# A change to a kernel

A Trainium2 kernel in raw Bass. Each change is traced through the code before it is run; then its result is given, and at the end why.

## The inputs

From the reference program:

~~~python
D_MODEL = 1024
BATCH = 1
SEQ = 1024
DEPTH = 2
GRID_W = 64
HEAD_DIM = D_MODEL // 16
GROUP_W = 4 * HEAD_DIM
MIX_WIDTH = 4 * GROUP_W
N_HEADS_A = 4
N_KV_A = 2
GQA_GROUP = N_HEADS_A // N_KV_A
N_HEADS_B = 4
MLA_Q_RANK = 3 * HEAD_DIM
MLA_KV_RANK = 2 * HEAD_DIM
MLA_NOPE = HEAD_DIM
MLA_ROPE = HEAD_DIM // 2
MLA_V = HEAD_DIM
N_HEADS_C = 4
DIFF_QK = HEAD_DIM // 2
DIFF_V = HEAD_DIM
N_HEADS_D = 4
NA_ROWS_MAX = 8
NA_COLS = 16
D_FF = 4 * D_MODEL
Q_BLOCK = 128
ROPE_BASE = 10000.0
EPS = 1e-6
A_COLS = (N_HEADS_A + 2 * N_KV_A) * HEAD_DIM
B_COLS = MLA_Q_RANK + MLA_KV_RANK + MLA_ROPE
C_COLS = 3 * GROUP_W
D_COLS = 3 * GROUP_W
IN_COLS = A_COLS + B_COLS + C_COLS + D_COLS
SPLITS = (A_COLS, A_COLS + B_COLS, A_COLS + B_COLS + C_COLS)
kernel_name = 'hybrid_parallel_heads_encoder'
_drawn_inputs = setup_inputs
def setup_inputs(seed: int = 0) -> dict:
    key = jax.random.key(seed)
    ks = jax.random.split(key, 26)
    L = DEPTH
    def dense(k, fan_in, fan_out):
        return jax.random.normal(k, (L, fan_in, fan_out), jnp.float32) * fan_in ** -0.5
    def gain(k, dim):
        return 1.0 + 0.02 * jax.random.normal(k, (L, dim), jnp.float32)
    def small(k, shape, sc):
        return sc * jax.random.normal(k, shape, jnp.float32)
    return {
        'x': jax.random.normal(ks[0], (BATCH, SEQ, D_MODEL), jnp.float32),
        'norm_mix_pre': gain(ks[1], D_MODEL),
        'norm_mix_post': gain(ks[2], D_MODEL),
        'norm_mlp_pre': gain(ks[3], D_MODEL),
        'norm_mlp_post': gain(ks[4], D_MODEL),
        'w_in': dense(ks[5], D_MODEL, IN_COLS),
        'a_q_norm': gain(ks[6], HEAD_DIM),
        'a_k_norm': gain(ks[7], HEAD_DIM),
        'b_cq_norm': gain(ks[8], MLA_Q_RANK),
        'b_ckv_norm': gain(ks[9], MLA_KV_RANK),
        'b_w_uq': dense(ks[10], MLA_Q_RANK, N_HEADS_B * (MLA_NOPE + MLA_ROPE)),
        'b_w_ukv': dense(ks[11], MLA_KV_RANK, N_HEADS_B * (MLA_NOPE + MLA_V)),
        'c_lambda_q1': small(ks[12], (L, DIFF_QK), 0.1),
        'c_lambda_k1': small(ks[13], (L, DIFF_QK), 0.1),
        'c_lambda_q2': small(ks[14], (L, DIFF_QK), 0.1),
        'c_lambda_k2': small(ks[15], (L, DIFF_QK), 0.1),
        'd_rel_bias': small(ks[16], (L, N_HEADS_D, 2 * NA_ROWS_MAX - 1, 2 * NA_COLS - 1), 0.1),
        'g_out_a': gain(ks[17], GROUP_W),
        'g_out_b': gain(ks[18], GROUP_W),
        'g_out_c': gain(ks[19], DIFF_V),
        'g_out_d': gain(ks[20], GROUP_W),
        'w_out': dense(ks[21], MIX_WIDTH, D_MODEL),
        'w_up': dense(ks[22], D_MODEL, D_FF),
        'w_down': dense(ks[23], D_FF, D_MODEL),
    }
def setup_inputs(seed=0):
    import zlib
    import numpy as np
    out = dict(_drawn_inputs(seed))
    spreads = {}
    factors = {'norm_mix_post': 2.98,
     'norm_mlp_pre': 3.546,
     'norm_mlp_post': 3.646,
     'a_q_norm': 7.639,
     'a_k_norm': 7.103,
     'b_cq_norm': 8.0,
     'b_ckv_norm': 3.879,
     'c_lambda_q2': 3.657,
     'c_lambda_k2': 2.975,
     'g_out_a': 5.992,
     'g_out_b': 6.314,
     'g_out_c': 8.0,
     'g_out_d': 6.119}
    for name, (base, spread) in spreads.items():
        noise = np.random.default_rng([zlib.crc32(name.encode()), seed]).standard_normal(out[name].shape)
        drawn = base * np.exp(spread * noise) if base else spread * noise
        out[name] = __import__('jax').numpy.asarray(drawn.astype(out[name].dtype))
    for name, factor in factors.items():
        out[name] = (out[name] * factor).astype(out[name].dtype)
    return out
~~~

## The kernel

This version passes the check below. Parts that the changes do not touch are left out, as marked.

~~~python
from contextlib import ExitStack
import itertools
import math
import numpy as np
import concourse.bass as bass
from concourse import mybir
ALU = mybir.AluOpType
ACT = mybir.ActivationFunctionType
AX_X = mybir.AxisListType.X
F32 = mybir.dt.float32
F32R = mybir.dt.float32r
P = 128
SEQ, D, DEPTH = 1024, 1024, 2
NT = SEQ // P
KT = D // P
HALF = 512
HD = 64
GRID_W = 64
NHEAD = 4
B_Q, B_KV, B_ROPE = 3 * HD, 2 * HD, HD // 2
# ... lines 21 to 23 left out
D0 = C0 + 12 * HD
FF = 4 * D
NA_R, NA_C = 8, 16
REL_C = 2 * NA_C - 1
REL_R = 2 * NA_R - 1
# ... lines 29 to 31 left out
MIN_START = 3.0e38
REL_PAD = 256
REL_ROW = REL_N + 2 * REL_PAD
GRID_H = SEQ // GRID_W
STRIP = P // GRID_H
REL_SPAN = REL_ROW + REL_C * GRID_H
SLOPES = [2.0 ** (-8.0 * (h + 1) / NHEAD) for h in range(NHEAD)]
def shape_constants():
# ... lines 40 to 52 left out
    rows = m % P // STRIP
# ... lines 54 to 66 left out
    }
# ... lines 68 to 74 stand in the diff
        self.now, self.by_name = 0, {}
# ... lines 76 to 88 left out
    def take(self, name, shape, dt=F32):
        size = 4 * math.prod(shape[1:])
        for span in self.spans:
            if span[1] - span[0] >= size:
                at, span[0] = span[0], span[0] + -(-size // 32) * 32
                return self.nc.alloc_sbuf_tensor_at(name, shape, dt, offset=self.base + at)
        raise ValueError(f"no room for {name}")
def build(nc, a, out):
    with ExitStack() as ctx:
        S = Sems(ctx, nc)
# ... lines 99 to 112 left out
        h_hi = sb(ctx, "h_hi", [P, KT, SEQ], F32R)
        h_lo = sb(ctx, "h_lo", [P, KT, SEQ], F32R)
        SB_END = 224 * 1024 - 32
        BASE = -(-(SB_END - nc.sbuf_bytes_remaining) // 32) * 32
        TOP = (SB_END - BASE) / 1024
        def arena(*spans):
            return Arena(nc, BASE, *spans)
        rel_scratch = nc.dram_tensor("rel_scratch", (DEPTH, REL_ROW), F32).ap()
        rel_rows = nc.dram_tensor("rel_rows", (DEPTH, P, REL_SPAN), F32).ap()
        cd_qk = nc.dram_tensor("cd_qk", (8, 2, P, SEQ), F32R).ap()
        cd_v = nc.dram_tensor("cd_v", (NT, P, 2 * NHEAD, P), F32R).ap()
        c_mix = nc.dram_tensor("c_mix", (NHEAD, P, NT, HD), F32).ap()
        NPAIR = FF // (2 * P)
# ... lines 126 to 136 left out
        def columns(src):
            return src.rearrange("(k p) n -> p k n", p=P)
        def transposes(pe, dst, src_of, n=8):
# ... lines 140 to 156 left out
        A_FIRST = 6
# ... lines 158 to 163 left out
        def tokens(t):
            return slice(t % NT * P, (t % NT + 1) * P)
        def front_stage(w, vec, wa_h, wa_l, opening):
# ... lines 167 to 173 stand in the diff
                for j, m in enumerate((arena((48, 68)), arena((0, 20)))):
                    ops.append({"q_s": m.take(f"c_q_s{j}", [P, 2, SEQ], F32R), "k_s": m.take(f"c_k_s{j}", [P, 2, SEQ], F32R),
                                "v_s": m.take(f"c_v_s{j}", [P, NT, P], F32R)})
                slots = (arena((20, 28)), arena((28, 36)), arena((68, 76)))
                u_h = [m.take(f"w_h{j}", [P, KT, P], F32R) for j, m in enumerate(slots)]
                u_l = [m.take(f"w_l{j}", [P, KT, P], F32R) for j, m in enumerate(slots)]
                u_raw = arena((76, 80)).take("w_raw", [P, KT, P])
                distance = arena((36, 43.5)).take("distance", [P, 2 * SEQ - P])
                mix_c = arena((43.5, 47.5)).take("mix_c", [P, 2, NT, HD])
# ... lines 183 to 187 left out
                st = arena((132, 140))
                st_h = st.take("p_h", [P, SEQ], F32R)
                st_l = st.take("p_l", [P, SEQ], F32R)
# ... lines 191 to 203 left out
                wv_h = arena((104, 120)).take("w_row_h", [P, KT, HALF], F32R)
# ... lines 205 to 211 stand in the diff
                    x = [m.take(f"x_first{j}", [P, NT // 2, D]) for j, m in enumerate((arena((48, 64)), arena((120, 136))))]
                    junk = arena((64, 68)).take("junk_first", [P, D])
                    gain = arena((40, 44)).take("gain_first", [P, D])
                    hn = [arena(span).take(f"hn_first{j}", [P, D]) for j, span in enumerate(((44, 48), (88, 92)))]
# ... lines 216 to 222 left out
                def unit_out(u):
                    return pair_of_banks(u_ps, 2 * u) if u < 2 else pair_of_banks(t_ps, 0)
                def unit_scale(u):
                    return 1.0 if u % 2 else c_scale[:, u // 2:u // 2 + 1] if u < 4 else -HD ** -0.5
                def s_ps(r):
# ... lines 228 to 234 stand in the diff
                    return (slice(None), n // 2 % 2, slice(b * NT // 2, (b + 1) * NT // 2),
                            slice(n % 2 * P, (n % 2 + 1) * P))
# ... lines 237 to 247 stand in the diff
                    return a_raw[r // 3][:, r % 3, :]
                @block.sync
                def _(sp):
# ... lines 251 to 254 left out
                    def unit(u):
                        if u >= 1:
                            sp.wait_ge(S["w_lo"], u)
                        sp.dma_start(u_raw[:, :, :], columns(w[:, unit_col[u]:unit_col[u] + P])).then_inc(S["w_landed"], 16)
                    def spill_values(t):
                        sp.wait_ge(S["v_lo"], t + 1)
                        sp.dma_start(cd_v[t].bitcast(F32), vt[:, t % 2].bitcast(F32)).then_inc(S[f"v_spilled{t % 2}"], 16)
                    def spill_half(u, j):
                        for part, src in enumerate((st_h, st_l)):
                            sp.dma_start(cd_qk[u, part][:, half(j)].bitcast(F32), src[:, half(j)].bitcast(F32)) \
                                .then_inc(S[f"spilled{j}"], 16)
# ... lines 266 to 268 left out
                            spill_half(u, j)
# ... lines 270 to 296 stand in the diff
                            if t == 0:
# ... lines 298 to 329 left out
                    for t in range(NT):
# ... lines 331 to 333 left out
                        if t == 4:
                            unit(2)
                    if opening:
                        spread_biases()
# ... lines 338 to 374 stand in the diff
                        clear_last(pool)
# ... lines 376 to 397 left out
                    def unit_weight_low(u):
                        pool.wait_ge(S["w_hi"], u + 1)
                        nc.gpsimd.tensor_tensor(u_l[u % 3][:, :, :], u_raw[:, :, :], u_h[u % 3][:, :, :], ALU.subtract) \
                            .then_inc(S["w_lo"], 1)
# ... lines 402 to 407 left out
                    for n in range(N_ALL):
# ... lines 409 to 413 left out
                        nc.gpsimd.tensor_tensor(first[:, n % 3, :], first[:, n % 3, :], second[:, n % 2, :],
# ... lines 415 to 422 stand in the diff
                @block.tensor
                def _(pe):
                    def row_product(i, k):
                        for x_, wt in ((h_hi, wv_h), (h_hi, wv_l), (h_lo, wv_h)):
# ... lines 427 to 429 left out
                        if k == KT - 1:
                            last.then_inc(S["row_done"], 1)
# ... lines 432 to 462 left out
                    for u in range(LEAD):
                        pe.wait_ge(S["w_lo"], u + 1)
                        if u < 2:
                            pe.wait_ge(S["row_taken"], NT - 2 + 2 * u)
                        for k in range(KT):
                            last = part_products(unit_out(u), u_h[u % 3][:, k, :], u_l[u % 3][:, k, :], h_hi[:, k, :],
                                                 h_lo[:, k, :], k == 0, k == KT - 1)
                        last.then_inc(S["gemm_done"], 1)
                    def fill(i, lo, hi):
# ... lines 472 to 483 stand in the diff
                    def scores(n, r):
# ... lines 485 to 489 left out
                        if t == 0 and r == 0:
                            pe.wait_ge(S[f"head_landed{h % 2}"], 16 * 9 * (h // 2 + 1))
                        for at in (0, HALF):
                            last = nc.tensor.matmul(s_ps(r)[:, at:at + HALF], ops[h % 2]["q_s"][:, r, tokens(t)],
                                                    ops[h % 2]["k_s"][:, r, at:at + HALF], start=True, stop=True)
                        last.then_inc(S["scores_done"], 1)
                    def turn(n, b):
                        if b == 0:
                            pe.wait_ge(S["combined"], n + 1)
                        if n == 0:
                            pe.wait_ge(S["lo_done"], LEAD)
                        else:
                            pe.wait_ge(S["pt_lo"], 2 * n + b - 1)
                        transposes(pe, t_ps[:, b, :], lambda k: first[:, n % 3, (4 * b + k) * P:(4 * b + k + 1) * P], 4) \
                            .then_inc(S["ptr_done"], 1)
# ... lines 505 to 511 stand in the diff
# ... lines 512 to 514 left out
                        if part == 1:
                            last.then_inc(S["pv_done"], 1)
                    def finish(g):
                        pe.wait_ge(S["ot_done"], g + 1)
# ... lines 519 to 527 stand in the diff
                        if 0 <= n - TURN_LAG < N_ALL:
# ... lines 529 to 540 left out
                def _(act):
                    def row_high(r):
# ... lines 543 to 546 left out
                        nc.scalar.activation(wv_h[:, r, :], row_source(r), ACT.Copy).then_inc(S["row_hi"], 1)
                    def a_row_high(r):
# ... lines 549 to 555 stand in the diff
                        act.wait_ge(S["row_done"], t + 1)
                        if t >= 2:
                            act.wait_ge(S[f"v_spilled{t % 2}"], 16 * (t // 2))
# ... lines 559 to 561 left out
                    def unit_weight_high(u):
                        if u >= 3:
                            act.wait_ge(S["gemm_done"], min(u - 2, LEAD))
                        if u >= 3 + LEAD:
                            act.wait_ge(S["fill_done"], 2 * (u - 2 - LEAD))
                        act.wait_ge(S["w_landed"], 16 * (u + 1))
                        nc.scalar.activation(u_h[u % 3][:, :, :], u_raw[:, :, :], ACT.Copy).then_inc(S["w_hi"], 1)
                    def unit_high(u):
# ... lines 570 to 575 left out
                        else:
                            for j in range(2):
                                act.wait_ge(S[f"spilled{j}"], 32 * u)
                        nc.scalar.activation(st_h[:, :], unit_out(u), ACT.Copy, scale=unit_scale(u)).then_inc(S["hi_done"], 1)
                    def fill_high(i):
# ... lines 581 to 587 stand in the diff
                        nc.scalar.activation(junk[:, :], x[t // 4][:, t % 4, :], ACT.Square,
# ... lines 589 to 669 left out
                    for n in range(N_ALL + VALUE_LAG):
# ... lines 671 to 678 left out
                        if n + 1 < N_ALL:
                            exponential(n + 1, 1)
# ... lines 681 to 688 stand in the diff
                        if n == N_ALL + 1:
                            a_row_high(0)
                        if n == N_ALL + 2:
                            for r in range(1, A_FIRST):
                                a_row_high(r)
                @block.vector
                def _(dve):
# ... lines 696 to 700 left out
                    def value_low(t):
# ... lines 702 to 705 left out
                        dve.sem_inc(S["row_taken"], 1)
                    def low_part(dst, src, hi, u):
                        if u % 2:
                            return nc.vector.tensor_tensor(dst, src, hi, ALU.subtract)
                        return nc.vector.scalar_tensor_tensor(out=dst, in0=src, scalar=unit_scale(u), in1=hi,
                                                              op0=ALU.mult, op1=ALU.subtract)
                    def unit_low(u):
                        dve.wait_ge(S["hi_done"], u + 1)
# ... lines 714 to 720 stand in the diff
                        if t >= 2:
# ... lines 722 to 725 left out
                    def h_low(t):
                        dve.wait_ge(S["h_hi_done"], t + 1)
                        nc.vector.tensor_tensor(h_lo[:, :, tokens(t)], by_feature(x_turned(t)),
                                                h_hi[:, :, tokens(t)], ALU.subtract).then_inc(S["h_lo_done"], 1)
# ... lines 730 to 744 left out
                    def maximum(n, r):
# ... lines 746 to 748 left out
                        nc.vector.tensor_tensor_reduce(out=s_ps(r), in0=s_ps(r),
                                                       in1=distance[:, (SEQ - P) - t * P:(SEQ - P) - t * P + SEQ],
                                                       scale=SLOPES[n // NT], scalar=MIN_START, op0=ALU.add, op1=ALU.min,
# ... lines 752 to 759 left out
                    def divide(g):
                        h = 2 * g // NT
# ... lines 762 to 768 stand in the diff
                    if opening:
# ... lines 770 to 773 left out
                    for j in range(2):
                        nc.vector.tensor_tensor_reduce(out=lj[:, j, :], in0=lv[:, 2 * j, :], in1=lv[:, 2 * j + 1, :],
                                                       scale=1.0, scalar=0.0, op0=ALU.mult, op1=ALU.add,
# ... lines 777 to 802 left out
        def rows_stage(w, vec, wq, wkv, A, B, w1_h, w1_l):
            q4, half = HD // 4, B_ROPE // 2
            NA, NB, QK = 8 * HD, B_Q + B_KV + B_ROPE, HD + B_ROPE
            R0, R1 = HD, HD + B_ROPE
            w_rows = (P, HD, P)
            with ExitStack() as c, nc.Block() as block:
# ... lines 809 to 818 left out
                at = arena((104, 128))
# ... lines 820 to 838 left out
                g_b = bt.take("b_gain", [P, B_Q + B_KV])
# ... lines 840 to 846 stand in the diff
                row_col = (A0, B0)
# ... lines 848 to 855 left out
                def unit_out(u):
                    return u_ps[:, 2 * (u % 2):2 * (u % 2) + 2, :].rearrange("p a n -> p (a n)")
# ... lines 858 to 862 left out
                def _(sp):
                    def row(q):
                        part, k = row_of(q)
# ... lines 866 to 882 left out
                    for k, rows in enumerate(w_rows[0:2]):
                        q_rows = wq[k * P:k * P + rows]
                        nope = bw_raw[0:rows, k, 0:2, :].rearrange("p u (h d) -> p (u h) d", h=2)
                        rope = bw_raw[0:rows, k, 2, :].rearrange("p (e d) -> p e d", e=NHEAD)
                        swap = bw_raw[0:rows, k, 3, :].rearrange("p (e d) -> p e d", e=NHEAD)
                        sp.dma_start(nope, q_rows[:, :, 0:HD]).then_inc(S["copy_landed"], 16)
                        sp.dma_start(rope, q_rows[:, :, HD:QK]).then_inc(S["copy_landed"], 16)
                        sp.dma_start(swap[:, :, 0:half], q_rows[:, :, HD + half:QK]).then_inc(S["copy_landed"], 16)
                        sp.dma_start(swap[:, :, half:B_ROPE], q_rows[:, :, HD:HD + half]).then_inc(S["copy_landed"], 16)
                    for j in range(2):
# ... lines 893 to 904 stand in the diff
                            .then_inc(S["stack_landed"], 16)
                    sp.wait_ge(S["rope_lo"], 1)
                    for e in range(NHEAD):
                        for dst, part in ((B["q_h"], rope_h), (B["q_l"], rope_l)):
# ... lines 909 to 914 stand in the diff
                    def row_low(q):
                        part, k = row_of(q)
                        hi, lo = row_dst[part]
# ... lines 918 to 921 left out
                    for k, rows in enumerate(w_rows):
# ... lines 923 to 928 stand in the diff
                        hi, lo = row_dst[i // NT]
                        n = row_width[i // NT]
                        for x, wt in ((h_hi, hi), (h_hi, lo), (h_lo, hi)):
# ... lines 932 to 934 left out
                        if k == KT - 1:
                            last.then_inc(S["row_done"], 1)
# ... lines 937 to 947 left out
                    for k in range(KT):
                        if k >= A_FIRST:
                            pe.wait_ge(S["row_lo"], k - A_FIRST + 1)
                        row_product(0, k)
                        row_product(1, k)
                    for i in range(2, 2 * NT):
                        if i == NT:
                            pe.wait_ge(S["row_lo"], N_ROWS)
                        if i >= 4:
                            pe.wait_ge(S["row_taken"], i - 3)
# ... lines 958 to 964 stand in the diff
                            rows = w_rows[k]
                            last = part_products(dst, bw_h[0:rows, k, j, :], bw_l[0:rows, k, j, :],
                                                 b_h[0:rows, k, :], b_l[0:rows, k, :], k == 0, k == 1)
                        return last
                    def key_unit(j, dst):
                        return part_products(dst, bw_h[:, 2, j, :], bw_l[:, 2, j, :], b_h[:, 2, :], b_l[:, 2, :], True, True)
                    def value_tiles(g, dst):
                        wv_h, wv_l = (x[:, 2, 2:4, :].rearrange("p u d -> p (u d)") for x in (bw_h, bw_l))
                        for i in range(4):
                            out_cols = dst[:, i * 2 * P:(i + 1) * 2 * P]
                            for x, wt in ((b_h, wv_h), (b_h, wv_l), (b_l, wv_h)):
                                last = nc.tensor.matmul(out_cols, x[:, 2, tokens(4 * g + i)], wt,
                                                        start=(x is b_h and wt is wv_h), stop=(x is b_l))
                        return last
                    pe.wait_ge(S["bw_lo"], 3)
                    pe.wait_ge(S["back_lo"], 2 * NT)
# ... lines 981 to 994 stand in the diff
                        part, k = row_of(q)
                        act.wait_ge(S[f"row_landed{q % 2}"], 16 * (q // 2 + 1))
                        nc.scalar.activation(row_dst[part][0][:, k, :], row_source(q), ACT.Copy).then_inc(S["row_hi"], 1)
                    def a_square(t):
                        act.wait_ge(S["row_done"], t + 1)
# ... lines 1000 to 1039 left out
                    def query_high(e):
                        act.wait_ge(S["q_gemm"], e // 2 + 1)
                        nc.scalar.activation(B["q_h"][0:HD, e, :], t_ps[e % 2 * HD:(e % 2 + 1) * HD, e // 2, :], ACT.Copy,
                                             scale=QK ** -0.5).then_inc(S["q_hi"], 1)
                    def key_high(e):
                        act.wait_ge(S["kv_gemm"], e // 2 + 1)
                        nc.scalar.activation(B["k_h"][0:HD, e, :], unit_out(e // 2)[e % 2 * HD:(e % 2 + 1) * HD], ACT.Copy) \
                            .then_inc(S["k_hi"], 1)
                    def head_values_high(g):
                        act.wait_ge(S["tt_done"], g + 1)
                        nc.scalar.activation(head_values(g)[:, :, :, 0:HD], value_products(g), ACT.Copy) \
                            .then_inc(S["tt_hi"], 1)
# ... lines 1052 to 1062 left out
                    for t in range(NT):
                        b_square(t)
# ... lines 1065 to 1079 stand in the diff
                    def after(ins):
# ... lines 1081 to 1105 left out
                        nc.vector.tensor_tensor(A["v_s"][:, :, t, HD:P],
                                                u_ps[:, t % 4, 6 * HD:NA].rearrange("p (k d) -> p k d", k=2),
                                                A["v_s"][:, :, t, 0:HD], ALU.subtract)
# ... lines 1109 to 1137 left out
                            nc.vector.tensor_tensor(A["k_s"][HD:P, :, tokens(j)],
                                                    t_ps[HD:P, j % 2, HALF:6 * P].rearrange("p (h n) -> p h n", h=2),
                                                    A["k_s"][HD:P, :, tokens(j)], ALU.subtract).then_inc(S["back_lo"], 1)
# ... lines 1141 to 1162 left out
                        dve.sem_inc(S["row_taken"], 1)
                        nc.vector.tensor_tensor(xb[:, t % 2, B_Q:B_Q + B_ROPE], b_t1[:, :], b_t2[:, :], ALU.add) \
                            .then_inc(S["b_res"], 1)
                    def rope():
                        dve.wait_ge(S["table_landed"], 16 * 2 * NHEAD)
                        dve.wait_ge(S["rope_gemm"], 1)
                        counted(nc.vector.scalar_tensor_tensor(out=roped[:, :], in0=t_ps[:, 0, :], scalar=QK ** -0.5,
                                                               in1=cs[:, 0, :], op0=ALU.mult, op1=ALU.mult))
                        after(nc.vector.scalar_tensor_tensor(out=t_ps[:, 1, :], in0=t_ps[:, 1, :], scalar=QK ** -0.5,
                                                             in1=cs[:, 1, :], op0=ALU.mult, op1=ALU.mult))
                        nc.vector.tensor_tensor(roped[:, :], roped[:, :], t_ps[:, 1, :], ALU.add) \
                            .then_inc(S["rope_done"], 1)
                    def rope_low():
                        dve.wait_ge(S["rope_hi"], 1)
                        nc.vector.tensor_tensor(rope_l[:, :], roped[:, :], rope_h[:, :], ALU.subtract) \
                            .then_inc(S["rope_lo"], 1)
                    def query_low(e):
                        dve.wait_ge(S["q_hi"], e + 1)
                        nc.vector.scalar_tensor_tensor(out=B["q_l"][0:HD, e, :],
                                                       in0=t_ps[e % 2 * HD:(e % 2 + 1) * HD, e // 2, :], scalar=QK ** -0.5,
                                                       in1=B["q_h"][0:HD, e, :], op0=ALU.mult, op1=ALU.subtract) \
                            .then_inc(S["q_lo"], 1)
# ... lines 1185 to 1188 left out
                    def head_values_low(g):
                        dve.wait_ge(S["tt_hi"], g + 1)
                        nc.vector.tensor_tensor(head_values(g)[:, :, :, HD:P], value_products(g),
                                                head_values(g)[:, :, :, 0:HD], ALU.subtract).then_inc(S["tt_lo"], 1)
# ... lines 1193 to 1200 left out
                    for t in range(NT):
                        b_norm(t)
# ... lines 1203 to 1216 stand in the diff
            n_groups = n_all // 2
# ... lines 1218 to 1227 left out
            with ExitStack() as c, nc.Block() as block:
# ... lines 1229 to 1235 left out
                t_ps = ps(c, f"t_ps_{tag}", [P, 2, HALF])
# ... lines 1237 to 1561 left out
        for layer in range(DEPTH):
# ... lines 1563 to 1598 left out
            def fetch_sums(sp, steps, ahead_of):
                def load(j):
                    if j in ahead_of:
                        ahead_of[j](sp)
                    if j >= 2:
                        sp.wait_ge(S["sums_done"], j - 1)
                    m, c0 = steps[j] // 2, steps[j] % 2 * Q
                    raw, _ = sum_blocks(j)
                    for par in range(2):
                        rows = wd[(2 * m + par) * P:(2 * m + par + 1) * P, :].rearrange("p (h n) -> p h n", h=2)
                        sp.dma_start(raw[:, par], rows[:, :, c0:c0 + Q]).then_inc(S[f"sum_landed{j % 2}"], 16)
                def store(j):
                    sp.wait_ge(S["sums_done"], j + 1)
                    m, c0 = steps[j] // 2, steps[j] % 2 * Q
                    _, dst = sum_blocks(j)
                    for half in range(2):
                        sp.dma_start(down_sums[2 * half:2 * half + 2, m, :, c0:c0 + Q].rearrange("h p n -> p h n"),
                                     dst[:, half]).then_inc(S[f"sums_stored{j % 2}"], 16)
                load(0)
                for j in range(len(steps)):
                    if j + 1 < len(steps):
                        load(j + 1)
                    store(j)
                for b in range(2):
                    sp.wait_ge(S[f"sums_stored{b}"], 32 * ((len(steps) + 1 - b) // 2))
# ... lines 1624 to 1638 left out
            sum_steps = range(0, 2 * NPAIR)
            def fetch_d(sp):
# ... lines 1641 to 1650 left out
            def fetch_biases(sp):
                sp.wait_ge(S["scores_done"], (N_MAPS_A + 2) * NT)
                sp.dma_start(seen[:, :], a["seen"]).then_inc(S["const_landed"], 16)
                sp.wait_ge(rel_copied, 16 * DEPTH)
                for h in range(NHEAD):
                    for s in range(3):
                        at = REL_PAD + h * REL_R * REL_C + (NA_R - 1) * REL_C + NA_C - 1 + (s - 1) * STRIP
                        src = bass.AP(rel_rows.tensor, layer * (P * REL_SPAN) + at,
                                      [[REL_SPAN, P], [REL_C, GRID_H], [1, STRIP]])
# ... lines 1660 to 1668 stand in the diff
                pool.wait_ge(S["const_landed"], 16)
                pool.wait_ge(S["bias_landed"], 16 * 3 * NHEAD)
                for h in range(NHEAD):
# ... lines 1672 to 1682 left out
            def b_map(e):
                QK = HD + B_ROPE
# ... lines 1685 to 2539 left out
~~~

## The check

Each version is built for the chip and then run in the instruction-level simulator with its race detector on. The run must end, and the outputs must be finite and agree with the reference within bounds. A version can fail by a data race, a semaphore race, a deadlock, NaN or inf, wrong values, a read of memory that it has not written, or a refusal by the build. The simulator fills memory that was never written with NaN and refuses most reads of bytes that still belong to an earlier tile. The race detector takes semaphore waits and drains, with what follows from them, as order. Queue order serves between TensorE's matmuls and transposes, except in the row-tile case below; on another engine it does not order a compute instruction's write after an earlier compute instruction's read, whatever the distance. It also counts as data races, when nothing orders them, two engines on one PSUM bank and 32-partition quadrant, reads included; two matmuls from different row tiles of one tiling mode into one bank and quadrant; and two Pool instructions in which different Q7 cores both read or both write the same 16 partitions, the cores being counted from each operand's start partition. A wait on an engine's compute instruction covers its earlier compute instructions. Most reads of SBUF or PSUM bytes last written under another tensor's name are refused, padding included.

## Change 1, to the kernel above

~~~diff
--- before.py
+++ after.py
@@ -68,7 +68,7 @@
     return {k: np.ascontiguousarray(v, dtype=np.float32) for k, v in tables.items()}
 BANK = 76
 N_MAPS_A = 4
-SUMS_IN_A = 17
+SUMS_IN_A = 24
 class Sems:
     def __init__(self, ctx, nc):
         self.banks = [[ctx.enter_context(nc.semaphore(f"event{b}_{i}")) for i in range(BANK)] for b in range(2)]
@@ -167,7 +167,7 @@
             TURN_LAG, VALUE_LAG = 2, 4
             N_ALL = NHEAD * NT
             LEAD = 3
-            FILLS = 2 * (8 - LEAD)
+            UNITS = 7
             W = HD // 2
             with ExitStack() as c, nc.Block() as block:
                 ops = []
@@ -205,7 +205,7 @@
                 wv_l = arena((0, 16)).take("w_row_l", [P, KT, HALF], F32R)
                 v_raw = arena((36, 40)).take("w_row_raw", [P, 2, HALF])
                 vt = arena((80, 88)).take("v_out", [P, 2, 2 * NHEAD, P], F32R)
-                a_raw = [arena(span).take(f"a_row_raw{j}", [P, A_FIRST // 2, HALF]) for j, span in enumerate(((20, 26), (36, 42)))]
+                a_raw = [arena(span).take(f"a_row_raw{j}", [P, A_FIRST // 2, HALF]) for j, span in enumerate(((28, 34), (36, 42)))]
                 u_ps = ps(c, "u_ps_p", [P, 4, HALF])
                 t_ps = ps(c, "t_ps_p", [P, 4, HALF])
                 if opening:
@@ -228,7 +228,8 @@
                     return pair_of_banks(u_ps, 2 * r)
                 ot_ps = t_ps[:, 2, 0:2 * P]
                 o_ps = t_ps[:, 2, 2 * P:2 * P + 2 * HD].rearrange("p (t d) -> p t d", t=2)
-                fill_ps = t_ps[:, 3, :]
+                def fill_ps(i):
+                    return t_ps[:, 2 if i == 1 else 3, :]
                 def turned(b):
                     return t_ps[:, b, :].rearrange("p (k n) -> p k n", k=NT // 2)
                 def place(n, b):
@@ -237,11 +238,16 @@
                 def half(i):
                     return slice(i % 2 * HALF, (i % 2 + 1) * HALF)
                 def fill_part(n):
-                    i = 1 if n == 1 else n // 4 + 1 if n >= 4 and n % 4 == 0 else FILLS
-                    return (i, 0, 3 * KT) if i < FILLS else None
+                    if n < 2:
+                        return 2, 12 * n, 12 * n + 12
+                    if 4 <= n < 28 and (n - 4) % 6 < 5:
+                        at = (n - 4) % 6
+                        return (n - 4) // 6 + 3, 5 * at, min(5 * at + 5, 3 * KT)
+                    if n in (32, 33):
+                        return 7, 12 * (n - 32), 12 * (n - 31)
+                    return None
                 def fill_taken(n):
-                    i = 1 if n == 2 else n // 4 + 1 if n >= 5 and n % 4 == 1 else FILLS
-                    return i if i < FILLS else None
+                    return n if n in (1, 2) else (n - 9) // 6 + 3 if 4 <= n < 28 and n % 6 == 3 else 7 if n == 34 else None
                 def row_source(r):
                     return rows_first[:, r, :] if r < ROWS_FIRST else v_raw[:, r % 2, :]
                 def a_source(r):
@@ -270,27 +276,32 @@
                     def spill_fill(i):
                         sp.wait_ge(S["fill_lo"], i + 1)
                         spill_half(LEAD + i // 2, i % 2)
+                    def stack(h, name, u, order):
+                        for j in range(2):
+                            sp.wait_ge(S[f"spilled{j}"], 32 * (u + 1))
+                        rows = slice(h % 2 * HD, (h % 2 + 1) * HD)
+                        for r, is_lo in enumerate(order):
+                            sp.dma_start(ops[h % 2][name][r * W:(r + 1) * W, :, :].bitcast(F32),
+                                         cd_qk[u, is_lo][rows].rearrange("(m p) n -> p m n", m=2).bitcast(F32)) \
+                                .then_inc(S[f"head_landed{h % 2}"], 16)
+                    def load_queries(h):
+                        stack(h, "q_s", h // 2 * 2, (0, 0, 1, 1))
+                    def load_keys(h):
+                        stack(h, "k_s", h // 2 * 2 + 1, (0, 1, 0, 1))
+                    def load_values(h):
+                        for j in range(2):
+                            sp.wait_ge(S[f"v_spilled{j}"], 16 * (NT // 2))
+                        sp.dma_start(ops[h % 2]["v_s"][:, :, :].bitcast(F32),
+                                     cd_v[:, :, h, :].rearrange("t p d -> p t d").bitcast(F32)) \
+                            .then_inc(S[f"head_landed{h % 2}"], 16)
                     def load_head(h):
-                        units = 2 * (h // 2) + 2
-                        for j in range(2):
-                            sp.wait_ge(S[f"spilled{j}"], 32 * units)
-                            sp.wait_ge(S[f"v_spilled{j}"], 16 * (NT // 2))
-                        if h == 0:
-                            sp.wait_ge(S["row_done"], NT)
-                        if h >= 2:
-                            sp.wait_ge(S["pv_done"], NT // 2 * (h - 1))
-                        dst = ops[h % 2]
-                        rows = slice(h % 2 * HD, (h % 2 + 1) * HD)
-                        for u, name, order in ((units - 2, "q_s", (0, 0, 1, 1)), (units - 1, "k_s", (0, 1, 0, 1))):
-                            for r, is_lo in enumerate(order):
-                                sp.dma_start(dst[name][r * W:(r + 1) * W, :, :].bitcast(F32),
-                                             cd_qk[u, is_lo][rows].rearrange("(m p) n -> p m n", m=2).bitcast(F32)) \
-                                    .then_inc(S[f"head_landed{h % 2}"], 16)
-                        sp.dma_start(dst["v_s"][:, :, :].bitcast(F32), cd_v[:, :, h, :].rearrange("t p d -> p t d").bitcast(F32)) \
-                            .then_inc(S[f"head_landed{h % 2}"], 16)
+                        sp.wait_ge(S["pv_done"], NT // 2 * (h - 1))
+                        load_queries(h)
+                        load_keys(h)
+                        load_values(h)
                     def spill_mix(h):
                         sp.wait_ge(S["pair_done"], NT // 2 * (h + 1))
-                        sp.dma_start(c_mix[h], mix_c[:, h % 2]).then_inc(S["c_spilled"], 16)
+                        sp.dma_start(c_mix[h], mix_c[:, h % 2]).then_inc(S[f"c_spilled{h % 2}"], 16)
                     def load_x():
                         for t in range(NT):
                             sp.dma_start(x[t // 4][:, t % 4, :], strip(a["x"], t)).then_inc(S[f"x_landed{t}"], 16)
@@ -338,37 +349,40 @@
                         sp.wait_ge(x_copied, 16 * NT)
                     unit(3)
                     spill_unit(0)
+                    sp.wait_ge(S["row_done"], NT)
+                    load_queries(0)
+                    load_values(0)
                     unit(4)
                     spill_unit(1)
-                    load_head(0)
-                    load_head(1)
+                    load_keys(0)
                     unit(5)
+                    load_queries(1)
+                    load_keys(1)
+                    load_values(1)
                     spill_unit(2)
                     spill_fill(0)
                     unit(6)
                     spill_fill(1)
-                    unit(7)
                     spill_fill(2)
+                    spill_fill(3)
                     load_head(2)
                     spill_mix(0)
-                    spill_fill(3)
                     spill_fill(4)
                     load_head(3)
                     spill_mix(1)
                     spill_fill(5)
                     spill_fill(6)
                     spill_mix(2)
-                    spill_fill(7)
                     sp.wait_ge(S["max_done"], 2 * N_ALL)
-                    sp.wait_ge(S["fill_done"], 8)
+                    sp.wait_ge(S["fill_done"], 4)
                     for r in range(A_FIRST):
                         sp.dma_start(a_source(r), w[r * P:(r + 1) * P, A0:A0 + 8 * HD]).then_inc(S[f"a_row_landed{r // 2}"], 16)
-                    spill_fill(8)
-                    spill_fill(9)
+                    spill_fill(7)
                     spill_mix(3)
                     for j in range(2):
-                        sp.wait_ge(S[f"spilled{j}"], 32 * 8)
-                    sp.wait_ge(S["c_spilled"], 16 * NHEAD)
+                        sp.wait_ge(S[f"spilled{j}"], 32 * UNITS)
+                    for j in range(2):
+                        sp.wait_ge(S[f"c_spilled{j}"], 16 * NHEAD // 2)
                 @block.gpsimd
                 def _(pool):
                     if not opening:
@@ -415,8 +429,6 @@
                                                 ALU.add).then_inc(S["combined"], 1)
                         if n == 4:
                             unit_weight_low(6)
-                        if n == 12:
-                            unit_weight_low(7)
                     for r in range(A_FIRST):
                         a_row_low(r)
                     pool.wait_ge(S["row_lo"], KT + A_FIRST)
@@ -472,12 +484,12 @@
                         u = LEAD + i // 2
                         if lo == 0:
                             pe.wait_ge(S["w_lo"], u + 1)
-                            if i >= 1:
-                                pe.wait_ge(S["fill_lo"], i)
+                            if i >= 2:
+                                pe.wait_ge(S["fill_lo"], 1 if i == 2 else i)
                         for at in range(lo, hi):
                             k, j = at // 3, at % 3
                             wt, x_ = ((u_h, h_hi), (u_h, h_lo), (u_l, h_hi))[j]
-                            last = nc.tensor.matmul(fill_ps, wt[u % 3][:, k, :], x_[:, k, half(i)], start=(at == 0),
+                            last = nc.tensor.matmul(fill_ps(i), wt[u % 3][:, k, :], x_[:, k, half(i)], start=(at == 0),
                                                     stop=(at == 3 * KT - 1))
                         if hi == 3 * KT:
                             last.then_inc(S["fill_done"], 1)
@@ -505,7 +517,9 @@
                     def values(g, part):
                         if part == 0:
                             pe.wait_ge(S["pt_lo"], 4 * g + 4)
-                            if g >= 1:
+                            if g == 0:
+                                pe.wait_ge(S["fill_lo"], 2)
+                            else:
                                 pe.wait_ge(S["pair_done"], g)
                         v = ops[2 * g // NT % 2]["v_s"]
                         for k in range(4 * part, 4 * part + 4):
@@ -519,9 +533,10 @@
                         for j in range(2):
                             last = nc.tensor.matmul(o_ps[:, j, :], ot[:, j * P:(j + 1) * P], fold[:, :], start=True, stop=True)
                         last.then_inc(S["o_done"], 1)
+                    fill(0, 0, 3 * KT)
                     scores(0, 0)
                     scores(0, 1)
-                    fill(0, 0, 3 * KT)
+                    fill(1, 0, 3 * KT)
                     for n in range(N_ALL + VALUE_LAG + 1):
                         if n + 1 < N_ALL:
                             scores(n + 1, 0)
@@ -549,7 +564,7 @@
                         if r == 0:
                             act.wait_ge(S["pv_done"], 3 * NT // 2)
                             act.wait_ge(S["fill_done"], 6)
-                            act.wait_ge(S["w_lo"], 8)
+                            act.wait_ge(S["w_lo"], UNITS)
                         act.wait_ge(S[f"a_row_landed{r // 2}"], 32)
                         nc.scalar.activation(wa_h[:, r, :], a_source(r), ACT.Copy).then_inc(S["row_hi"], 1)
                     def value_high(t):
@@ -581,7 +596,7 @@
                         u = LEAD + i // 2
                         act.wait_ge(S["fill_done"], i + 1)
                         act.wait_ge(S[f"spilled{i % 2}"], 32 * u)
-                        nc.scalar.activation(st_h[:, half(i)], fill_ps, ACT.Copy, scale=unit_scale(u)) \
+                        nc.scalar.activation(st_h[:, half(i)], fill_ps(i), ACT.Copy, scale=unit_scale(u)) \
                             .then_inc(S["fill_hi"], 1)
                     def x_square(t):
                         act.wait_ge(S[f"x_landed{t}"], 16)
@@ -681,8 +696,6 @@
                             scale_sum(n + 1)
                         if n == 4:
                             unit_weight_high(6)
-                        if n == 12:
-                            unit_weight_high(7)
                         s = n - VALUE_LAG
                         if s >= 1 and s % 2 == 1:
                             lift(s // 2)
@@ -714,7 +727,7 @@
                         low_part(st_l[:, :], unit_out(u), st_h[:, :], u).then_inc(S["lo_done"], 1)
                     def fill_low(i):
                         dve.wait_ge(S["fill_hi"], i + 1)
-                        low_part(st_l[:, half(i)], fill_ps, st_h[:, half(i)], LEAD + i // 2).then_inc(S["fill_lo"], 1)
+                        low_part(st_l[:, half(i)], fill_ps(i), st_h[:, half(i)], LEAD + i // 2).then_inc(S["fill_lo"], 1)
                     def x_norm(t):
                         dve.wait_ge(S["x_rooted"], t + 1)
                         after(nc.vector.reciprocal(stat[:, t:t + 1], stat[:, t:t + 1]))
@@ -762,7 +775,7 @@
                         dve.wait_ge(S["o_done"], g + 1)
                         dve.wait_ge(S["ratio_done"], 2 * g + 2)
                         if h >= 2 and 2 * g % NT == 0:
-                            dve.wait_ge(S["c_spilled"], 16 * (h - 1))
+                            dve.wait_ge(S[f"c_spilled{h % 2}"], 16 * (h // 2))
                         nc.vector.tensor_tensor(mix_c[:, h % 2, 2 * g % NT:2 * g % NT + 2, :], o_ps,
                                                 rz[:, 0, 2 * g:2 * g + 2].unsqueeze(2).to_broadcast([P, 2, HD]), ALU.mult) \
                             .then_inc(S["pair_done"], 1)
@@ -840,7 +853,14 @@
                 b_t1 = bt.take("b_t1", [P, B_ROPE])
                 b_t2 = bt.take("b_t2", [P, B_ROPE])
                 xb = bt.take("b_xn", [P, 2, 3 * P])
-                cs = arena((48, 56)).take("cos_sin", [P, 2, SEQ])
+                um = arena((48, 64))
+                cs = um.take("cos_sin", [P, 2, SEQ])
+                u_h = um.take("w_h7", [P, KT, P], F32R)
+                u_l = um.take("w_l7", [P, KT, P], F32R)
+                u_raw = arena((76, 80)).take("w_raw7", [P, KT, P])
+                st = arena((134, 142))
+                st_h = st.take("p_h7", [P, SEQ], F32R)
+                st_l = st.take("p_l7", [P, SEQ], F32R)
                 b_st = arena((142, TOP)).take("b_st", [P, 2, NT])
                 u_ps = ps(c, "u_ps_p", [P, 4, HALF])
                 t_ps = ps(c, "t_ps_p", [P, 2, SEQ])
@@ -893,12 +913,16 @@
                         sp.dma_start(bw_raw[:, 2, 2 * j:2 * j + 2, :].rearrange("p u (h d) -> p (u h) d", h=2),
                                      wkv[:, :, j * HD:(j + 1) * HD]).then_inc(S["copy_landed"], 16)
                     sp.wait_ge(S["row_done"], NT)
+                    last_col = D0 + 4 * HD + P
+                    sp.dma_start(u_raw[:, :, :], columns(w[:, last_col:last_col + P])).then_inc(S["w_landed"], 16)
                     for j in range(2):
                         for e in range(NHEAD):
                             sp.dma_start(cs[e * B_ROPE:(e + 1) * B_ROPE, j, :],
                                          a["cos_sin_b"][j * B_ROPE:(j + 1) * B_ROPE, :]).then_inc(S["table_landed"], 16)
-                    sp.wait_ge(S["row_done"], 2 * NT)
                     sp.wait_ge(S["back_lo"], 2 * NT)
+                    sp.wait_ge(S["unit_lo"], 1)
+                    for part, src_ in enumerate((st_h, st_l)):
+                        sp.dma_start(cd_qk[7, part].bitcast(F32), src_[:, :].bitcast(F32)).then_inc(S["spilled"], 16)
                     for dst, part in ((B["k_h"], b_h), (B["k_l"], b_l)):
                         sp.dma_start(dst[R0:R1, :, :].bitcast(F32),
                                      part[R0:R1, 1, :].bitcast(F32).unsqueeze(1).to_broadcast([B_ROPE, NHEAD, SEQ])) \
@@ -909,6 +933,7 @@
                             sp.dma_start(dst[R0:R1, e, :].bitcast(F32), part[e * B_ROPE:(e + 1) * B_ROPE, :].bitcast(F32)) \
                                 .then_inc(S["stack_landed"], 16)
                     sp.wait_ge(S["stack_landed"], 16 * (2 + 2 * NHEAD))
+                    sp.wait_ge(S["spilled"], 32)
                 @block.gpsimd
                 def _(pool):
                     clear_last(pool)
@@ -923,6 +948,8 @@
                         pool.wait_ge(S["bw_hi"], k + 1)
                         nc.gpsimd.tensor_tensor(bw_l[0:rows, k, :, :], bw_raw[0:rows, k, :, :],
                                                 bw_h[0:rows, k, :, :], ALU.subtract).then_inc(S["bw_lo"], 1)
+                    pool.wait_ge(S["w_hi"], 1)
+                    nc.gpsimd.tensor_tensor(u_l[:, :, :], u_raw[:, :, :], u_h[:, :, :], ALU.subtract).then_inc(S["w_lo"], 1)
                 @block.tensor
                 def _(pe):
                     def row_product(i, k):
@@ -958,7 +985,18 @@
                         for k in range(KT):
                             row_product(i, k)
                         turn_back(i - 2)
+                    def unit_half(j):
+                        o, tok = u_ps[:, j, :], slice(j * HALF, (j + 1) * HALF)
+                        for k in range(KT):
+                            for wt, x in ((u_h, h_hi), (u_h, h_lo), (u_l, h_hi)):
+                                last = nc.tensor.matmul(o, wt[:, k, :], x[:, k, tok], start=(k == 0 and x is h_hi and wt is u_h),
+                                                        stop=(k == KT - 1 and wt is u_l))
+                        return last
+                    pe.wait_ge(S["w_lo"], 1)
+                    pe.wait_ge(S["row_taken"], 2 * NT - 2)
+                    unit_half(0)
                     turn_back(2 * NT - 2)
+                    unit_half(1).then_inc(S["unit_done"], 1)
                     turn_back(2 * NT - 1)
                     def query_unit(j, dst):
                         for k in range(2):
@@ -981,14 +1019,15 @@
                     query_unit(2, t_ps[:, 0, :])
                     query_unit(3, t_ps[:, 1, :]).then_inc(S["rope_gemm"], 1)
                     pe.wait_ge(S["row_taken"], 2 * NT)
-                    for j in range(2):
-                        key_unit(j, unit_out(j)).then_inc(S["kv_gemm"], 1)
+                    pe.wait_ge(S["unit_lo"], 1)
+                    for g in range(2):
+                        value_tiles(g, unit_out(g)).then_inc(S["tt_done"], 1)
                     pe.wait_ge(S["rope_done"], 1)
                     for j in range(2):
                         query_unit(j, t_ps[:, j, :]).then_inc(S["q_gemm"], 1)
-                    for g in range(2):
-                        pe.wait_ge(S["k_lo"], 2 * (g + 1))
-                        value_tiles(g, unit_out(g)).then_inc(S["tt_done"], 1)
+                    for j in range(2):
+                        pe.wait_ge(S["tt_lo"], j + 1)
+                        key_unit(j, unit_out(j)).then_inc(S["kv_gemm"], 1)
                 @block.scalar
                 def _(act):
                     def row_high(q):
@@ -1065,15 +1104,20 @@
                         back_high(NT + t - 2)
                         if t == 1:
                             b_weights_high()
+                        if t == 3:
+                            act.wait_ge(S["w_landed"], 16)
+                            nc.scalar.activation(u_h[:, :, :], u_raw[:, :, :], ACT.Copy).then_inc(S["w_hi"], 1)
                     back_high(2 * NT - 2)
                     back_high(2 * NT - 1)
-                    for e in range(NHEAD):
-                        key_high(e)
+                    act.wait_ge(S["unit_done"], 1)
+                    nc.scalar.activation(st_h[:, :], unit_out(0), ACT.Copy).then_inc(S["unit_hi"], 1)
+                    head_values_high(0)
+                    head_values_high(1)
                     rope_high()
                     for e in range(NHEAD):
                         query_high(e)
-                    head_values_high(0)
-                    head_values_high(1)
+                    for e in range(NHEAD):
+                        key_high(e)
                 @block.vector
                 def _(dve):
                     step = [0]
@@ -1203,14 +1247,16 @@
                         back_low(NT + t - 2)
                     back_low(2 * NT - 2)
                     back_low(2 * NT - 1)
+                    dve.wait_ge(S["unit_hi"], 1)
+                    nc.vector.tensor_tensor(st_l[:, :], unit_out(0), st_h[:, :], ALU.subtract).then_inc(S["unit_lo"], 1)
+                    rope()
+                    head_values_low(0)
+                    rope_low()
+                    head_values_low(1)
+                    for e in range(NHEAD):
+                        query_low(e)
                     for e in range(NHEAD):
                         key_low(e)
-                    rope()
-                    rope_low()
-                    for e in range(NHEAD):
-                        query_low(e)
-                    head_values_low(0)
-                    head_values_low(1)
             end_stage()
         def attention_stage(tag, mem, prob_mem, maps, tiles, mix_cols, mix, fetch=None, values_landed=0, pool_work=None):
             n_all = len(maps) * NT
@@ -1660,9 +1706,10 @@
                         sp.dma_start(edge[:, h, s * P:(s + 1) * P].rearrange("p (r c) -> p r c", c=STRIP), src) \
                             .then_inc(S["bias_landed"], 16)
             def fetch_ab(sp):
-                fetch_sums(sp, sum_steps, {SUMS_IN_A: fetch_d, SUMS_IN_A + 10: fetch_biases})
+                fetch_sums(sp, sum_steps, {SUMS_IN_A: fetch_d})
                 for h in range(NHEAD):
                     sp.dma_start(mix[:, :, (8 + h) * HD:(9 + h) * HD], c_mix[h]).then_inc(S["c_landed"], 16)
+                fetch_biases(sp)
                 sp.wait_ge(S["copy_landed"], 16 * 24)
                 sp.wait_ge(S["c_landed"], 16 * NHEAD)
             def mask_bias(pool):
~~~

### Trace

1. Hunks in order.
- `SUMS_IN_A` goes 17 to 24.
- Front stage: `FILLS` is replaced by `UNITS = 7`, so unit 7 leaves this stage.
- `a_raw[0]` moves from (20, 26) to (28, 34).
- `fill_ps` becomes a function: t_ps bank 2 for fill 1, bank 3 otherwise. `fill_part` and `fill_taken` get new schedules.
- SP: `load_head` is split into queries, keys and values, and `c_spilled` into two semaphores. Unit 7 and fills 8, 9 are dropped.
- Pool and ACT lose unit 7 at n == 12.
- PE: `fill` waits change, `values(0)` waits on `fill_lo`, and fill 0 moves before the scores.
- Rows stage: new `w_h7`, `w_l7`, `w_raw7`, `p_h7`, `p_l7`; unit 7 is computed in u_ps banks 0 and 1. The key and value products swap order.
- `fetch_biases` moves behind the sums and the c_mix loads.

2. Fill schedule by hand. n=0 gives (2,0,12) and n=1 gives (2,12,24). n=4..8 gives fill 3 in pieces 0-5, 5-10, 10-15, 15-20, 20-24. n=10..14 is fill 4, n=16..20 fill 5, n=22..26 fill 6. n=32 and 33 are the halves of fill 7. `start=(at == 0)` occurs once per fill, and `hi == 3 * KT` once, so `fill_done` reaches 8. `fill_taken` gives 1, 2, then n=9, 15, 21, 27 for fills 3..6, and 34 for fill 7. Each comes after its last piece.
Does the loop call these past n=31? The old formulas had fill 9 at n=32, taken at n=33, so those calls were not limited to N_ALL. PE runs to 36 and ACT to 35. The DVE loop header is left out.

3. Banks 2 and 3. Fill 0 writes bank 3 and fill 1 bank 2. Fill 2 writes bank 3 after `fill_lo` 1, which comes after both the ACT and the DVE read of fill 0. Could fill 2 overwrite fill 1 before it is read? They use different banks. Fill 3 waits for 3, fill 4 for 4, fill 7 for 7. The o and ot areas share bank 2; values(0) first waits `fill_lo` 2, and its output precedes `finish(0)` through `ot_done`. Turns use banks 0 and 1. An accumulation in bank 3 split over several n is undisturbed, because the other starts clear only their own banks.

4. Weight slots. Unit 3 is in slot 0, unit 4 in slot 1, unit 5 in slot 2, unit 6 in slot 0. Unit 6 waits `fill_done` 2*(6-2-3)=2, thus both fills of unit 3. `a_raw[0]` at 28..34 lies on slot 1 (28..36), whose last user is now unit 4, in fills 2 and 3. SP waits `fill_done` 4, which is exactly those. The old address would have lain on unit 6, still needed at n=33. `a_raw[1]` on `distance` waits `max_done` 64. Slot 2 is freed by `fill_done` 6 and u_raw by `w_lo` 7, both awaited in `a_row_high(0)`.

5. The first heads' loads. load_queries(0) follows `row_done` 8 and `spilled` 32, load_keys(0) waits 64, and load_values waits `v_spilled` 64 each. ops[1] at 0..20 overlies `wv_l` (0, 16), which PE last reads before `row_done` 8, awaited earlier on the same SP. Each head posts 4+4+1 = 9 increments, so `16 * 9 * (h // 2 + 1)` still needs all of them. Heads 2 and 3 wait `pv_done` 4 and 8.

6. Is there a cycle through SP? unit(4) needs `w_lo` 4 and early spills only. unit(5) needs `w_lo` 5. PE's fill 0 needs unit 3's weights, loaded before load_queries(0). fill_high(0) needs `spilled0` 96, i.e. spill_unit(2), which stands before spill_fill(0). unit(6) needs `fill_lo` 1 and `w_lo` 6; ACT takes it at n=4. Fill 2 at n=0 needs `w_lo` 5; the ACT and Pool calls for units 4 and 5 are in left-out lines, so their placement is not visible. Nothing printed makes them depend on the loop: their ACT wait is only `gemm_done`.
Middle trips: spill_fill(3) needs n=9, load_head(2) needs pv_done 4 around n=12, and scores(16) is issued at n=15. spill_fill(4) needs n=15 and precedes load_head(3), wanted at n=23. fill_high(6) at n=27 needs `spilled0` 192, from spill_fill(4). At the end, fill_high(7) needs spill_fill(5), already issued. The closing 32*7 = 224 per half equals seven units.

7. `c_spilled`: divide with h=2 waits c_spilled0 at 16, and h=3 c_spilled1 at 16. The closing wait is 16*4//2 = 32 each, from heads 0,2 and 1,3. Increments for one slot are serialized by these waits, so no partial counts mix.

8. Rows-stage memory. cs takes 8 KiB, u_h and u_l 4 KiB each: exactly 48..64. The stack st takes 134..142, meeting b_st at 142. cs and u_raw are loaded after `row_done` 8; u_h is written after `w_landed`, u_l after `w_hi`. Do the A weights lie in 48..80? The front waits in `a_row_high` agree with that, but their allocation, the end of `bt` and the places of A and B are left out, so this remains unseen.

9. Unit 7 itself. `D0 + 4 * HD + P` is the second key pair, scale 1.0. unit_half(0) waits `row_taken` 14: rows 12 and 13 in banks 0 and 1 are taken, while rows 14 and 15 live in banks 2 and 3. `start` holds only for k=0 with u_h and h_hi; `stop` only for k=7 with u_l. The second half carries `unit_done`, and matmuls complete in program order (the Trainium skill's TensorE page), so it covers both halves. ACT writes st_h after `unit_done`, DVE st_l after `unit_hi`, and SP spills after `unit_lo` 1 and waits for 32. The VectorE subtraction has one PSUM input, and Pool's operands are all SBUF. ACT at t=3 needs `w_landed`, which needs PE's first eight rows; that does not wait on ACT's t=3.

10. The swapped products. value_tiles(0) writes banks 0 and 1 after `unit_lo` 1, value_tiles(1) banks 2 and 3 after `row_taken` 16. key_unit(j) waits `tt_lo` j+1, so the values have been read by both engines. query_unit(0) waits `rope_done`, after rope's reads of t_ps. ACT order is unit, values, rope, query, key; DVE order is unit, rope, values 0, rope_low, values 1, query, key. rope needs `rope_gemm`, earlier on PE than the value tiles, so no cycle forms. The removed `row_done` 16 wait is implied by `back_lo` 16. ACT's values may now be written before rope reads cs; whether `head_values` overlies cs is in left-out lines.

11. Attention fetch. There are 32 sum steps, so fetch_d at 24 still occurs, while 24+10 would not; the direct call replaces it. Pool waits for biases in `mask_bias`; if it ran between sums this would block, but the call site is left out. The `scores_done` 48 wait stays and mask loads only come later. The c_mix loads no longer stand behind it.

12. Weighing: the printed waits close every new bank and slot reuse. The riskiest new access is PE's fill 1 in bank 2, shared with the o and ot areas, closed by `pe.wait_ge(S["fill_lo"], 2)`. What remains is unseen: the rows-stage placement at 134..142 and 56..64, and Pool's order around `mask_bias`. The forecast is a pass, with an overlap race as the main alternative.

Verdict before the run: it passes the check (chance of passing: 80 in 100).

### Result

The version passed the check. It also gave the right result on a Trainium2 chip.

## Why change 1 passed

A near version failed with a semaphore race:

~~~text
SemaphoreRace: DVE (I-3042) waits for semaphore $130 event0_30 >= 16, which can be met by SP (I-267) (incremented it to 16) and also by SP (I-288) (incremented it to 32): on hardware the wait may pass after either.
~~~

From that version to this one:

~~~diff
--- before.py
+++ after.py
@@ -302,5 +302,5 @@
                     def spill_mix(h):
                         sp.wait_ge(S["pair_done"], NT // 2 * (h + 1))
-                        sp.dma_start(c_mix[h], mix_c[:, h % 2]).then_inc(S["c_spilled"], 16)
+                        sp.dma_start(c_mix[h], mix_c[:, h % 2]).then_inc(S[f"c_spilled{h % 2}"], 16)
                     def load_x():
                         for t in range(NT):
@@ -382,5 +382,6 @@
                     for j in range(2):
                         sp.wait_ge(S[f"spilled{j}"], 32 * UNITS)
-                    sp.wait_ge(S["c_spilled"], 16 * NHEAD)
+                    for j in range(2):
+                        sp.wait_ge(S[f"c_spilled{j}"], 16 * NHEAD // 2)
                 @block.gpsimd
                 def _(pool):
@@ -775,5 +776,5 @@
                         dve.wait_ge(S["ratio_done"], 2 * g + 2)
                         if h >= 2 and 2 * g % NT == 0:
-                            dve.wait_ge(S["c_spilled"], 16 * (h - 1))
+                            dve.wait_ge(S[f"c_spilled{h % 2}"], 16 * (h // 2))
                         nc.vector.tensor_tensor(mix_c[:, h % 2, 2 * g % NT:2 * g % NT + 2, :], o_ps,
                                                 rz[:, 0, 2 * g:2 * g + 2].unsqueeze(2).to_broadcast([P, 2, HD]), ALU.mult) \
~~~

The easiest break is the guard on reusing a `mix_c` slot. Before head 2 writes slot 0, DVE must know that `spill_mix(0)` has landed. Here `dve.wait_ge(S[f"c_spilled{h % 2}"], 16 * (h // 2))` waits for 16 on slot 0's semaphore. Its next increment, `spill_mix(2)`, needs `pair_done` 12, reached only after that wait.

The near version had one `c_spilled` and waited for `16 * (h - 1)` = 16. `spill_mix(1)` needs only `pair_done` 8, which `divide(7)` gives before DVE reaches the wait. No printed wait orders its increment after `spill_mix(0)`'s either, so it could supply the 16 too. The message names that pattern; that SP I-267 and I-288 are `spill_mix(0)` and `spill_mix(1)` is likely.

The single semaphore also stood in the passing kernel. Its likely protection was SP order: `spill_fill(3)` followed `spill_mix(0)`, and `fill_high(5)` at n=17 waited for `spilled1` 160. The checker likely took that wait to put `spill_mix(0)`'s increment before `divide(7)`, and so before `spill_mix(1)`'s increment. The change puts `spill_fill(3)` first. The printed covering waits now come later: PE's `head_landed1` wait for head 3 in `scores(24, 0)`, issued at n=23, and `fill_high(6)` for `spilled0` 192 at n=27, both likely after `divide(7)`. The old form's behaviour on a chip is not run.

The trace in hindsight. The forecast was right. Step 7 decided it: each slot's increments are serialized by DVE's own waits, recounted as 16 and 16, then 32 and 32 at the close. It did not say that moving `spill_fill(3)` ahead of `spill_mix(0)` made the split necessary.

Step 6 is false in "unit(4) needs `w_lo` 4 and early spills only": `sp.wait_ge(S["row_done"], NT)`, so 8, and the `v_spilled` waits of 64 in `load_values(0)` also precede it. Its "their ACT wait is only `gemm_done`" is false too: `unit_weight_high` also waits for `w_landed` at `16 * (u + 1)`, so it depends on SP reaching `unit(u)`. No cycle follows.

Steps 2, 6, 8, 10 and 11 rested partly on left-out lines: the DVE loop header, the placement of units 4 and 5, the arena overlaps and the `mask_bias` call. The pass settles these doubts for the check, and the right result on the chip agrees.

To carry over. When DMA issues are reordered on a queue, check each wait on a semaphore shared by alternating buffers: can the other buffer's DMA supply the count, and did a moved DMA's wait order the first one before?
